# A change to a kernel

A Trainium2 kernel in raw Bass. Each change is traced through the code before it is run; then its result is given, and at the end why.

## The inputs

From the reference program:

~~~python
D_MODEL = 1024
BATCH = 1
SEQ = 512
DEPTH = 1
DEC_BATCH = 1
DEC_SEQ = 32
PAST_LEN = 1024
CHUNK = 64
D_MIX = D_MODEL
D_MLSTM = D_MIX // 2
D_RET = D_MIX - D_MLSTM
H_M = 4
H_R = 4
DH_M = D_MLSTM // H_M
DH_R = D_RET // H_R
D_FF = ((8 * D_MODEL // 3 + 255) // 256) * 256
D_IN = 4 * D_MLSTM + 4 * D_RET + 2 * H_M
ROPE_BASE = 10000.0
EPS = 1e-6
GN_EPS = 1e-5
LOG_GAMMA = np.log(1.0 - 2.0 ** (-5.0 - np.arange(H_R))).astype(np.float32)
kernel_name = "hymba_mlstm_retention_macaron_stream_step"
_drawn_inputs = setup_inputs
def setup_inputs(seed: int = 0) -> dict:
    key = jax.random.key(seed)
    ks = jax.random.split(key, 24)
    nrm = jax.random.normal
    gain = lambda k, d: 1.0 + 0.02 * nrm(k, (DEPTH, d), jnp.float32)
    b_gates = jnp.concatenate([
        0.1 * nrm(ks[10], (DEPTH, H_M), jnp.float32),
        jnp.linspace(3.0, 6.0, H_M, dtype=jnp.float32)[None, :] + 0.1 * nrm(ks[11], (DEPTH, H_M), jnp.float32)], axis=-1)
    return {
        "x_prompt": nrm(ks[0], (BATCH, SEQ, D_MODEL), jnp.float32),
        "x_sample": nrm(ks[1], (DEC_BATCH, DEC_SEQ, D_MODEL), jnp.float32),
        "state_mlstm_C": 0.1 * nrm(ks[2], (DEPTH, DEC_BATCH, H_M, DH_M, DH_M), jnp.float32),
        "state_mlstm_n": 0.1 * nrm(ks[3], (DEPTH, DEC_BATCH, H_M, DH_M), jnp.float32),
        "state_mlstm_m": 0.5 * nrm(ks[4], (DEPTH, DEC_BATCH, H_M), jnp.float32),
        "state_ret_R": 0.1 * nrm(ks[5], (DEPTH, DEC_BATCH, H_R, DH_R, DH_R), jnp.float32),
        "g_ffn1": gain(ks[6], D_MODEL),
        "w_ffn1_gate": nrm(ks[7], (DEPTH, D_MODEL, D_FF), jnp.float32) * D_MODEL ** -0.5,
        "w_ffn1_up": nrm(ks[8], (DEPTH, D_MODEL, D_FF), jnp.float32) * D_MODEL ** -0.5,
        "w_ffn1_down": nrm(ks[9], (DEPTH, D_FF, D_MODEL), jnp.float32) * D_FF ** -0.5,
        "g_mix": gain(ks[12], D_MODEL),
        "w_in": nrm(ks[13], (DEPTH, D_MODEL, D_IN), jnp.float32) * D_MODEL ** -0.5,
        "b_gates": b_gates,
        "g_gn_mlstm": gain(ks[14], D_MLSTM),
        "g_gn_ret": gain(ks[15], D_RET),
        "w_out": nrm(ks[16], (DEPTH, D_MIX, D_MODEL), jnp.float32) * D_MIX ** -0.5,
        "g_ffn2": gain(ks[17], D_MODEL),
        "w_ffn2_gate": nrm(ks[18], (DEPTH, D_MODEL, D_FF), jnp.float32) * D_MODEL ** -0.5,
        "w_ffn2_up": nrm(ks[19], (DEPTH, D_MODEL, D_FF), jnp.float32) * D_MODEL ** -0.5,
        "w_ffn2_down": nrm(ks[20], (DEPTH, D_FF, D_MODEL), jnp.float32) * D_FF ** -0.5,
        "g_final": 1.0 + 0.02 * nrm(ks[21], (D_MODEL,), jnp.float32),
    }
def setup_inputs(seed=0):
    import zlib
    import numpy as np
    out = dict(_drawn_inputs(seed))
    spreads = {}
    factors = {'g_ffn1': 3.336, 'g_gn_mlstm': 8.0, 'g_gn_ret': 7.545, 'g_ffn2': 8.0, 'g_final': 2.743}
    for name, (base, spread) in spreads.items():
        noise = np.random.default_rng([zlib.crc32(name.encode()), seed]).standard_normal(out[name].shape)
        drawn = base * np.exp(spread * noise) if base else spread * noise
        out[name] = __import__('jax').numpy.asarray(drawn.astype(out[name].dtype))
    for name, factor in factors.items():
        out[name] = (out[name] * factor).astype(out[name].dtype)
    return out
~~~

## The kernel

This version passes the check below. Parts that the changes do not touch are left out, as marked.

~~~python
from contextlib import ExitStack
import numpy as np
import concourse.bass as bass
from concourse import mybir
ALU = mybir.AluOpType
ACT = mybir.ActivationFunctionType
F32 = mybir.dt.float32
F32R = mybir.dt.float32r
P = 128
H = 4
EPS = 1e-6
GN_EPS = 1e-5
PAST_LEN = 1024
ROPE_BASE = 10000.0
LOG_GAMMA = np.log(1.0 - 2.0 ** (-5.0 - np.arange(H))).astype(np.float32)
def shape_tables(tp, ts):
# ... lines 17 to 25 left out
    scale = np.float32(P ** -0.5)
    decay = [np.where(diff >= 0, np.exp(lg * np.maximum(diff, 0)), 0).astype(np.float32) * scale for lg in LOG_GAMMA]
    cross = [np.broadcast_to(np.exp(lg * (idx + 1)), (P, P)) for lg in LOG_GAMMA]
    tail = np.stack([np.exp(lg * (P - 1 - idx)) * scale for lg in LOG_GAMMA], 1)
    tail_s = np.stack([np.exp(lg * np.maximum(ts - 1 - idx, 0)) * scale for lg in LOG_GAMMA], 1)
    cols = [np.concatenate([cos, cos]), np.concatenate([sin, -sin]), *decay, *cross, tail, tail_s]
    table = np.ascontiguousarray(np.concatenate(cols, axis=1).astype(np.float32))
    assert table.shape == (P, 2 * t + 8 * P + 8)
    return table
def hybrid_trunk_step(nc, x_prompt, x_sample, state_mlstm_C, state_mlstm_n, state_mlstm_m, state_ret_R,
# ... lines 36 to 39 left out
    TP, D = x_prompt.shape[1], x_prompt.shape[2]
    TS = x_sample.shape[1]
    T = TP + TS
# ... lines 43 to 46 left out
    NC = TP // P
    CH = [slice(c * P, (c + 1) * P) for c in range(NC)] + [slice(TP, T)]
    V1 = P + 1
    assert D == 8 * P and T % 2 == 0 and TH <= 512 and TP == 512 and TS == 32
# ... lines 51 to 98 left out
    STEPS = NP + 2 * DOWNS
# ... lines 100 to 108 left out
        return next(c for c in range(3) if p in PAIRS[c])
# ... lines 110 to 115 left out
    STEP_DOWN = PAIRS[0].stop - 1
# ... lines 117 to 143 left out
    with ExitStack() as ctx:
        at = {"next": -(-nc.sbuf_base // 32) * 32}
        def sb(name, shape, dt=F32):
            handle = nc.alloc_sbuf_tensor_at(name, shape, dt, offset=at["next"])
            at["next"] += -(-int(np.prod(shape[1:])) * 4 // 32) * 32
            return handle
# ... lines 150 to 158 left out
        sq_sum, ident = sum_ident[:, 0:T], sum_ident[:, T:T + P]
# ... lines 160 to 208 left out
        at["next"] = h_region + (STD // 2) * 2 * BLOCKS * TH * 4
        x_hat = sb("x_hat", [P, DT, T])
        x_sum = sb("x_sum", [P, 2, KH, TH])
        gate_s = sb("gate_s", [P, T])
        gate_r = sb("gate_r", [P, T])
        assert at["next"] <= h_op_end
        at["next"] = h_region
        h_raw = sb("h_raw", [P, GROUPS, 2, BLOCKS, TH])
        at["next"] = h_region
        h_hi = sb("h_hi", [P, FIRST_TILES, T], F32R)
        h_lo_region = at["next"]
        h_lo = sb("h_lo", [P, FIRST_TILES, T], F32R)
        assert at["next"] <= h_region + (STD // 2) * 2 * BLOCKS * TH * 4
        at["next"] = h_lo_region
        h_plain = sb("h_plain", [P, FIRST_TILES, T])
        at["next"] = stage_region
        y_hi_m = sb("y_hi_m", [P, H, T], F32R)
        y_lo_m = sb("y_lo_m", [P, H, T], F32R)
        y_ret_region = at["next"]
        y_hi_r = sb("y_hi_r", [P, H, T], F32R)
        y_lo_r = sb("y_lo_r", [P, H, T], F32R)
        y_ret_end = at["next"]
        at["next"] = y_ret_region
        rows = sb("rows", [H, 5, T])
        row_cols = sb("row_cols", [64, T])
# ... lines 234 to 240 stand in the diff
        state_in = sb("state_in", [P, 2 * H, V1])
        state_p = sb("state_p", [P, 2 * H, V1])
        state_s = sb("state_s", [P, 2 * H, V1])
        chain = sb("chain", [P, NC - 1, V1])
        mlstm_only = at["next"]
        weights_arg = sb("weights_arg", [P, T])
        weights = sb("weights", [P, T])
        gate_copy = weights[0:32 + H, :]
        at["next"] = mlstm_only
        rot = sb("rot", [P, 2, T])
        past = sb("past", [P, T])
        q_past = sq_sum
        score_tail = sb("score_tail", [P, T + (NC + 1) * P])
        scores = score_tail[:, 0:T]
        k_tail = score_tail[:, T:T + (NC + 1) * P].rearrange("p (c d) -> p c d", d=P)
        v_tok = sb("v_tok", [P, NC + 1, V1])
        o_tok = sb("o_tok", [P, NC + 1, P])
        gate_act_region = at["next"]
        gate_act = sb("gate_act", [P, T])
        y_f = sb("y_f", [P, T])
        after_y_f = at["next"]
        at["next"] = gate_act_region
        bm_split = sb("bm_split", [H, 2, T], F32R)
# ... lines 264 to 275 stand in the diff
        assert at["next"] <= nc.sbuf_usable_end, (at["next"], nc.sbuf_usable_end, ffn_end, mixer_end)
        I_ROW, F_ROW, E_ROW, LF_ROW, M_ROW = range(5)
        B_ROW, BM_ROW = F_ROW, E_ROW
        M_PREV, M_OUT = 4, 9
        ACT_CHUNKS = (NC - 1, NC)
        COS, SIN, DECAY, CROSS = 0, T, 2 * T, 2 * T + H * P
        TAIL, TAIL_S = CROSS + H * P, CROSS + H * P + H
        row_copy = nc.dram_tensor("row_copy", (H, T), F32, kind="Internal").ap()
        dense = [ctx.enter_context(nc.psum_tensor(f"dense{n}", [P, 2, 512], F32)) for n in range(2)]
        X = ctx.enter_context(nc.psum_tensor("core_banks", [P, 4, 512], F32))
        def bank_of(t):
            for first in T_STD:
                if 0 <= t - first < 2 * STD:
                    return (dense[0], dense[1], X[:, 2:4, :])[(t - first) % 3]
            return dense[(t - (t > T_OUT + 2)) % 2]
        def mixed(c, cols=slice(0, P)):
            b, o = (2, c) if c < 3 else (3, c - 3)
            return X[0:P if c < NC else TS, b, o * V1 + cols.start:o * V1 + cols.stop]
        def out_tile(j):
            return X[:, 2:4, :] if j == 2 else bank_of(T_OUT + j)
        def turned_sample(j):
            d = j // 2
            return (dense[d % 2][0:TS, 1, 0:P] if j % 2 else X[0:TS, d % 2, 0:P])
        def last_turn(c, j):
            m = j - (DT - 2)
            if c == NC:
                return X[0:TS, 1 - m, (2 + m) * P:(3 + m) * P]
            a = 2 * (c % 2) + m
            bank = X[:, 2, :] if c < 2 else X[:, 3, :] if m else dense[1][:, 1, :]
            return bank[:, a * P:(a + 1) * P]
        def end_square(j):
            return sq_sum if j == 0 else rstd[:, :] if j in (DT - 4, DT - 1) else sq[:, :]
        def final_sum(c):
            return dense[0][0:P if c < NC else TS, 0 if c < 2 else 1, c:c + 1]
# ... lines 310 to 315 stand in the diff
            return flat[:, a:a + P]
        def y_hi(kt):
            return (y_hi_m if kt < H else y_hi_r)[:, kt % H, :]
        def y_lo(kt):
            return (y_lo_m if kt < H else y_lo_r)[:, kt % H, :]
        def block_of(buf, n, o):
            q = (2 * (U_DOWN[n] % 4) + o) % 8
            return buf[:, q // 2, KH * (q % 2):KH * (q % 2) + KH, :]
        def source_area(e, a, slots):
            part = w_raw[:, RAW_OF[a // 2], KH * (a % 2):KH * (a % 2 + slots), :] if e else w_src[:, a:a + slots, :, :]
            return part.rearrange("p k m -> p (k m)") if e else part.rearrange("p s k m -> p (s k m)")
        def both_sides(e, o):
            return source_area(e, 2 * SIDES[o][0], 2).rearrange("p (k w) -> p k w", w=2 * P)
        def source(e, o):
            if o in SIDES:
                m = SIDES[o][1]
                return both_sides(e, o)[:, :, m * P:(m + 1) * P]
            return source_area(e, ALONE[o], 1).rearrange("p (k m) -> p k m", m=P)
        def unit_raw(s):
            return in_first[:, :, :] if s == U_IN else w_raw[:, s % RAW, 0:k_tiles(s), :]
        def pair_banks(e):
            return dense[e][:, 0, 0:TH], dense[e][:, 1, 0:TH], X[:, e, 0:TH]
        def x_op(early, late, o):
            return early[:, o, :, :] if o < 3 else late[:, o - 3, :, :]
        def x_source(o):
# ... lines 341 to 400 left out
        table_loaded = sem("table_loaded")
        mixer_consts = sem("mixer_consts")
# ... lines 403 to 469 left out
        def chained(eng, s):
            count = [0]
            def link(ins):
                count[0] += 1
                ins.then_inc(s, 1)
                eng.wait_ge(s, count[0])
            return link
# ... lines 477 to 485 left out
        def _(sp):
            def load_x(c):
                if c == NC - 1:
                    sp.dma_start(x_tok[:, c, 0:D // 2], x_prompt[0, CH[c], 0:D // 2]).then_inc(x_loaded[c], 16)
                    sp.dma_start(x_tok[:, c, D // 2:D], x_prompt[0, CH[c], D // 2:D]).then_inc(x_end_loaded, 16)
                elif c < NC:
                    sp.dma_start(x_tok[:, c, :], x_prompt[0, CH[c], :]).then_inc(x_loaded[c], 16)
# ... lines 493 to 518 left out
            def load_blocks(n, g, quarter):
                e, first, second = g % 2, STEPS * n, STEPS * n + STEP_DOWN + 1
                blocks = ((1, both_sides(e, 1), quarter(0, 0, 2)), (4, source(e, 4), quarter(0, 1)),
                          (5, both_sides(e, 5), quarter(1, 0, 2)))
                for o, out, view in blocks:
                    if g == first:
                        sp.wait_ge(unit_done, U_STD[n] + 1)
                    elif g == first + 1:
# ... lines 527 to 563 left out
            for h in range(2 * H):
# ... lines 565 to 567 left out
                if h == 0:
                    sp.wait_ge(product_done, BLOCKS * STEPS)
                    sp.dma_start(table[:, :], tables[:, :]).then_inc(table_loaded, 16)
# ... lines 571 to 590 left out
            for c in (0, 1, 2, 3, NC):
                sp.wait_ge(y_done[c], Y_PARTS[c])
                if c < NC:
                    sp.dma_start(y_prompt[0, CH[c], :], y_tok[:, c, :]).then_inc(stored, 16)
# ... lines 595 to 598 left out
        def _(pe):
# ... lines 600 to 631 left out
            def norm_sums_of(n):
# ... lines 633 to 636 left out
                else:
                    pe.wait_ge(x_rstd_ready, 1)
                    out = whole(X[:, 0:2, :])
                    for c in range(NC + 1):
                        n_c = P if c < NC else TS
                        last = nc.tensor.transpose(out[:, CH[c]], x_rstd[0:n_c, c:c + 1].broadcast_to([n_c, P]), ident[0:n_c, 0:n_c])
# ... lines 643 to 827 left out
            def turn_out(j):
# ... lines 829 to 831 left out
                for c in range(NC):
                    nc.tensor.transpose(X[:, 2 + j % 2, CH[c]], x_gain[:, j % 2, CH[c]], ident[:, :])
                nc.tensor.transpose(turned_sample(j), x_gain[:, j % 2, TP:T], ident[:, :]).then_inc(out_turned, 1)
            def turn_last(step):
                pe.wait_ge(x_gained, DT - 2 + step + 2)
                pe.wait_ge(out_taken, DT - 2)
                for j in ((DT - 2, DT - 1), (DT - 1,), (DT - 2,))[step]:
                    for c in END_CHUNKS[min(step, 1)]:
                        last = nc.tensor.transpose(last_turn(c, j), x_gain[:, j % 2, CH[c]], ident[:, :])
                last.then_inc(out_turned, 1)
            def sum_last(step):
                pe.wait_ge(last_summed, step + 1)
                for c in END_CHUNKS[step]:
                    last = nc.tensor.matmul(final_sum(c), sq_last[:, 0, CH[c]], ones[:, 0:1], start=True, stop=True)
                last.then_inc(final_sums, 1)
            def turn_dummies(n):
                for _ in range(n):
                    nc.tensor.transpose(X[:, 1, 0:P], ident[:, :], ident[:, :])
# ... lines 850 to 853 left out
            for c, half in X_PIECES:
                if (c, half) == (2, 0):
                    pe.wait_ge(gains_loaded, 16 * 6)
                    nc.tensor.transpose(X[:, 3, 0:5 * DT], gain_rows[:, :], ident[0:5 * DT, 0:5 * DT]).then_inc(gains_moved, 1)
                pe.wait_ge(x_end_loaded if (c, half) == (NC - 1, 1) else x_loaded[c], 16)
                if c == NC:
                    for j in range(SAMPLE_TURNS):
                        last = nc.tensor.transpose(X[:, 2, j * P:(j + 1) * P], x_tok[:, c, j * P:(j + 1) * P], ident[:, :])
                else:
                    if c >= 2:
                        pe.wait_ge(x_taken, X_BY_DVE.index((c - 2, half)) + 1)
                    for k in range(DT // 2):
                        j = half * DT // 2 + k
                        last = nc.tensor.transpose(dense[c % 2][:, half, k * P:(k + 1) * P], x_tok[:, c, j * P:(j + 1) * P],
                                                   ident[:, :])
                last.then_inc(x_moved, 1)
            pe.wait_ge(picks_ready, 1)
            pe.wait_ge(x_summed, X_ORDER.index(NC) + 1)
            nc.tensor.matmul(X[0:TS, 0, 0:1], sample_pick[:, :], x_sums[:, NC:NC + 1], start=True, stop=True)\
                .then_inc(sample_summed, 1)
            turn_dummies(KEEP_WARM)
            ffn(0, 0)
            def p(h, what, cols):
                return projected(h, what)[:, cols]
            def step_scores(h):
                if h >= H:
                    pe.wait_ge(rotated, 2 * (h - H) + 2)
                pe.wait_ge(evicted, T_IN + 4 * h + 3)
                if h:
                    pe.wait_ge(normed, h)
                    pe.wait_ge(normed_act, h)
                else:
# ... lines 886 to 899 stand in the diff
                pe.wait_ge(scores_weighted, h + 1)
                pe.wait_ge(v_ready, h + 1)
                for c in range(NC + 1):
                    b, o = (0, c) if c < 3 else (1, c - 3)
                    last = nc.tensor.matmul(X[:, b, o * V1:(o + 1) * V1], k_tail[:, c, :], v_tok[:, c, :],
                                            start=True, stop=True)
                last.then_inc(updates_done, 1)
            def step_mix(h):
                pe.wait_ge(states_ready, h + 1)
                pe.wait_ge(q_past_ready, h + 1)
                if h == 0:
                    pe.wait_ge(state_loaded, 16 * (2 + H))
                for c in range(NC + 1):
                    b, o = (2, c) if c < 3 else (3, c - 3)
                    out = X[:, b, o * V1:(o + 1) * V1]
                    block = slice(c * P, (c + 1) * P)
                    last = nc.tensor.matmul(out, score_tail[:, block], v_tok[:, c, :], start=True, stop=c == 0)
                    if c:
                        state = chain[:, c - 1, :] if c < NC else state_in[:, h, :]
                        last = nc.tensor.matmul(out, sum_ident[:, block], state, start=False, stop=True)
                last.then_inc(mixed_done, 1)
            def step_turn(h):
                pe.wait_ge(normed, h + 1)
                pe.wait_ge(normed_act, h + 1)
                flat = X[:, 0:2, :].rearrange("p a b -> p (a b)")
                for c in range(NC):
                    nc.tensor.transpose(flat[:, CH[c]], o_tok[:, c, :], ident[:, :])
                nc.tensor.transpose(flat[:, TP:TP + P], o_tok[:, NC, :], ident[:, :]).then_inc(turned, 1)
            def first_rows():
                pe.wait_ge(gate_cols_ready, 1)
                pe.wait_ge(bm_split_ready, 1)
                for out, cols in ((X[:, 2, :], slice(0, TP)), (X[:, 3, 0:TS], slice(TP, T))):
# ... lines 932 to 934 left out
            def gate_columns():
                pe.wait_ge(gate_rows_ready, 1)
                for c in range(NC):
                    nc.tensor.transpose(X[:, 2, c * 64:(c + 1) * 64], row_cols[:, CH[c]], ident[0:64, 0:64])
                nc.tensor.transpose(X[0:TS, 2, NC * 64:(NC + 1) * 64], row_cols[:, TP:T], ident[0:64, 0:64])
# ... lines 940 to 1000 left out
        def _(act):
            link = chained(act, act_step)
            def split_hi(i, s, step):
                if s >= U_END:
                    return
                if s == U_GATE:
                    act.wait_ge(gates_loaded, 16 * 4)
                    act.wait_ge(gate_slots_zeroed, 1)
                    for n in range(2):
                        last = nc.scalar.activation(w_hi[:, s % 4, :, 32 * n:32 * n + H], w_gates[:, :, H * n:H * (n + 1)], ACT.Copy)
# ... lines 1011 to 1025 left out
                nc.scalar.activation(w_hi[:, s % 4, 0:k_tiles(s), :], raw, ACT.Copy).then_inc(w_hi_ready, 1)
# ... lines 1027 to 1030 left out
            def normed_hi(i, j, t, g, step):
# ... lines 1032 to 1034 left out
                nc.scalar.activation(xg_hi[:, j + step * i, :], xT[:, j + step * i, :], ACT.Copy,
                                     scale=gains[:, bass.ds(g + j + step * i, 1)]).then_inc(xg_hi_ready, 1)
            def root(n):
                act.wait_ge(norm_sums, n + 1)
                if n == 0:
                    nc.scalar.activation(rstd[:, :], whole(X[:, 0:2, :]), ACT.Copy).then_inc(rstd_ready, 1)
                    return
                nc.scalar.activation(rstd[:, :].rearrange("p (a b) -> p a b", a=2), X[:, 0:2, 0:TH], ACT.Sqrt, scale=1.0 / D,
# ... lines 1043 to 1056 left out
            def block_to_hi(n, g, o):
# ... lines 1058 to 1070 left out
                nc.scalar.activation(block_of(w_hi, n, o), source(e, o), ACT.Copy).then_inc(block_hi, 1)
# ... lines 1072 to 1076 left out
            def x_to_hi(n, o):
# ... lines 1078 to 1080 left out
                nc.scalar.activation(x_op(x_op_hi, x_late_hi, o), x_source(o), ACT.Copy, scale=-1.0 if o == 6 else 1.0)\
                    .then_inc(x_op_hi_ready, 1)
            def copy_product(n, p, o):
# ... lines 1084 to 1092 left out
                nc.scalar.activation(out, pair_banks(e)[BANK[o]], ACT.Copy).then_inc(product_copied, 1)
            def h_to_hi(n, k, o):
# ... lines 1095 to 1098 left out
                nc.scalar.activation(h_op[:, k % GROUPS, 0, o, :], h_source(k, o), ACT.Copy, scale=-1.0 if o == 6 else 1.0)\
                    .then_inc(h_op_hi_ready, 1)
            def first_to_hi(n, slot):
# ... lines 1102 to 1105 left out
                nc.scalar.activation(h_hi[:, slot, :], h_plain[:, slot, :], ACT.Copy).then_inc(first_h_hi, 1)
# ... lines 1107 to 1112 left out
            def silu_last(n, p, Q):
                act.wait_ge(product_done, BLOCKS * step_of_pair(n, p) + BLOCKS)
                nc.scalar.activation(pair_gate[0][:, TH:T], pair_banks(0)[0], ACT.Silu, scale=-1.0).then_inc(pair_gate_silu, 1)
# ... lines 1116 to 1191 left out
            def times_gain(j):
# ... lines 1193 to 1195 left out
                nc.scalar.activation(x_gain[:, j % 2, :], xT[:, j, :], ACT.Copy,
                                     scale=gains[:, G_FINAL + j:G_FINAL + j + 1]).then_inc(x_gained, 1)
# ... lines 1198 to 1227 left out
            def last_times_gain(j, half, o):
                act.wait_ge(down_taken, BLOCKS * down_index(1, 2, DOWNS - 1) + LAST_ORDER.index(o) + 1)
                act.wait_ge(out_turned, j - 1)
                nc.scalar.activation(x_gain[:, j % 2, HALF_COLS[half]], xT[:, j, HALF_COLS[half]], ACT.Copy,
                                     scale=gains[:, G_FINAL + j:G_FINAL + j + 1]).then_inc(x_gained, 1)
            def last_root(step):
                act.wait_ge(final_sums, step + 1)
                if step:
                    nc.scalar.activation(rms_tok[0:TS, 0, NC:NC + 1], final_sum(NC), ACT.Sqrt, scale=1.0 / D, bias=eps[0:TS, :])
                bank, a = dense[0][:, step, :], 2 * step
                nc.scalar.activation(rms_tok[:, 0, a:a + 2], bank[:, a:a + 2], ACT.Sqrt, scale=1.0 / D, bias=eps[:, :])\
                    .then_inc(final_root, 1)
            def scale_chunk(c, cols):
                act.wait_ge(final_rstd, 1 if c < 2 else 2)
                act.wait_ge(out_taken, DT - 1 if c < 2 else DT + 1)
                nc.scalar.activation(y_tok[:, c, cols], y_tok[:, c, cols], ACT.Copy, scale=rms_tok[:, 1, c:c + 1])\
# ... lines 1244 to 1262 left out
            link(nc.scalar.activation(unused[:, :], eps[:, :], ACT.Square))
# ... lines 1264 to 1275 left out
            nc.scalar.activation(gains[:, :], X[:, 3, 0:5 * DT], ACT.Copy).then_inc(gains_ready, 1)
# ... lines 1277 to 1279 left out
            nc.scalar.activation(xT[:, a:a + DT // 2, CH[c]], dense[c % 2][:, half, :].rearrange("p (k d) -> p k d", d=P), ACT.Copy)\
                .then_inc(x_taken_act, 1)
            def quarter_to_hi(u, q):
                k = slice(q * DT // 4, (q + 1) * DT // 4)
                act.wait_ge(quarter_loaded[u][q], 16)
                nc.scalar.activation(w_hi[:, u, k, :], w_raw[:, u, k, :], ACT.Copy).then_inc(quarter_hi[u], 1)
            quarter_to_hi(0, 0)
            for j in range(DT):
                act.wait_ge(x_taken, len(X_BY_DVE) - (j < DT // 2))
                if j == DT // 2:
                    act.wait_ge(x_taken_act, 1)
                normed_hi(0, j, None, G_FFN1, 0)
                if j == 0:
                    quarter_to_hi(1, 0)
                if j == 1:
                    quarter_to_hi(0, 1)
                    quarter_to_hi(1, 1)
                if j == 3:
                    for u in range(2):
                        act.wait_ge(w_loaded[u], 16)
                        nc.scalar.activation(w_hi[:, u, DT // 2:DT, :], w_raw[:, u, DT // 2:DT, :], ACT.Copy).then_inc(w_hi_ready, 1)
            for n, c in enumerate(X_ORDER[-2:]):
                square_x(len(X_ORDER) - 2 + n, c)
            ffn(0, 0)
            def step_values(h):
                act.wait_ge(scores_done, h + 1)
                if h:
                    act.wait_ge(mixed_done, h)
                if h == 0:
                    act.wait_ge(mixer_consts, 1)
# ... lines 1310 to 1318 stand in the diff
                if h:
                    act.wait_ge(y_ready, h)
                nc.scalar.activation(gate_act[:, :], projected(h, 3), ACT.Sigmoid if h < H else ACT.Silu)\
                    .then_inc(gate_act_ready, 1)
            def step_o(h):
                act.wait_ge(shift_ready, h + 1)
                if h:
                    act.wait_ge(turned, h)
                for c in ACT_CHUNKS:
                    n = P if c < NC else TS
                    last = nc.scalar.activation(o_tok[0:n, c, :], mixed(c), ACT.Identity,
                                                scale=small[0:n, 4, c:c + 1], bias=small[0:n, 5, c:c + 1])
                last.then_inc(normed_act, 1)
            def step_y(h):
                act.wait_ge(y_ready, h + 1)
                nc.scalar.activation(y_hi(h), y_f[:, :], ACT.Copy).then_inc(y_hi_ready, 1)
            def step_weights(h):
                act.wait_ge(arg_ready, h + 1)
                if h:
                    act.wait_ge(scores_weighted, h)
                for c in range(NC + 1):
                    n = P if c < NC else TS
                    last = nc.scalar.activation(weights[0:n, CH[c]], weights_arg[0:n, CH[c]], ACT.Exp,
                                                bias=key_col[0:n, c, h:h + 1])
                last.then_inc(weights_ready, 1)
# ... lines 1344 to 1346 left out
                for c in range(NC + 1):
                    if h:
                        source = row_all[:, h % 2, CH[c]]
                    else:
                        source = X[:, 2, CH[c]] if c < NC else X[:, 3, 0:TS]
                    last = nc.scalar.activation(past[:, CH[c]], source, ACT.Exp, bias=m_prev_all[:, h, c:c + 1])
# ... lines 1353 to 1356 left out
            link(nc.scalar.activation(unused[:, :], eps[:, :], ACT.Exp))
            act.wait_ge(gates_biased, 1)
            link(nc.scalar.activation(rows[:, E_ROW, :], rows[:, F_ROW, :], ACT.Abs))
            link(nc.scalar.activation(rows[:, LF_ROW, :], rows[:, E_ROW, :], ACT.Exp, scale=-1.0))
            nc.scalar.activation(rows[:, E_ROW, :], rows[:, LF_ROW, :], ACT.Ln, bias=ones[0:H, 0:1]).then_inc(gates_ln, 1)
            link(nc.scalar.activation(unused[:, :], eps[:, :], ACT.Exp))
            for h in range(2 * H):
                for u in range(4):
                    if h or u in (1, 3):
                        split_hi(0, U_IN + 4 * h + u + 2, 0)
                    if h == 0 and u == 1:
                        act.wait_ge(mixer_consts, 1)
                        nc.scalar.activation(sel_r[:, :, :], sel[:, :, :], ACT.Copy)
# ... lines 1370 to 1373 left out
                    if h == 0 and u == 2:
                        act.wait_ge(gate_rows_ready, 1)
                        nc.scalar.activation(bm_split[:, 0, :], rows[:, BM_ROW, :], ACT.Copy).then_inc(bm_hi_ready, 1)
                        act.wait_ge(gate_cols_moved, 1)
                        cols = X[:, 2, 0:(NC + 1) * 64].rearrange("p (c q) -> p c q", q=64)
                        nc.scalar.activation(key_col[:, 0:NC, :], cols[:, 0:NC, 0:H], ACT.Copy)
                        nc.scalar.activation(key_col[0:TS, NC, :], cols[0:TS, NC, 0:H], ACT.Copy)
                        nc.scalar.activation(neg_m_exp[:, 0:NC, :], cols[:, 0:NC, 32:32 + H], ACT.Exp)
                        nc.scalar.activation(neg_m_exp[0:TS, NC, :], cols[0:TS, NC, 32:32 + H], ACT.Exp)
                        nc.scalar.activation(m_prev_all[:, :, :], X[:, 3, 0:H * (NC + 1)].rearrange("p (h c) -> p h c", h=H),
                                             ACT.Copy).then_inc(gate_cols_ready, 1)
# ... lines 1385 to 1404 left out
        def _(dve):
            link = chained(dve, dve_step)
# ... lines 1407 to 1812 left out
            for c, half in X_BY_DVE:
                dve.wait_ge(x_moved, X_PIECES.index((c, half)) + 1)
                if c < NC:
                    tiles = dense[c % 2][:, half, :].rearrange("p (k d) -> p k d", d=P)
                    a = half * DT // 2
                    nc.vector.tensor_copy(xT[:, a:a + DT // 2, CH[c]], tiles).then_inc(x_taken, 1)
                else:
                    tiles = X[:, 2, 0:SAMPLE_COLS].rearrange("p (j t q) -> p j q t", t=TS, q=SAMPLE_PARTS)
                    nc.vector.tensor_copy(xT[:, :, CH[c]].rearrange("p (q j) t -> p j q t", j=SAMPLE_TURNS), tiles)\
# ... lines 1822 to 1846 left out
            def take(t, out, scale=None):
                if scale is None:
                    return nc.vector.tensor_tensor(split_cols(out), halves(bank_of(t)), split_cols(rstd[:, :]), ALU.mult)
                return nc.vector.scalar_tensor_tensor(split_cols(out), halves(bank_of(t)), scale, split_cols(rstd[:, :]),
                                                      ALU.mult, ALU.mult)
            def take_rotated(t, n):
# ... lines 1853 to 1857 left out
                nc.vector.tensor_tensor(split_cols(rot[:, 0, :]), tile, split_cols(table[:, COS:COS + T]), ALU.mult)
                for a, b in ((0, 64), (64, 0)):
                    last = nc.vector.tensor_tensor(split_cols(rot[a:a + 64, 1, :]), tile[b:b + 64],
                                                   split_cols(table[b:b + 64, SIN:SIN + T]), ALU.mult)
# ... lines 1862 to 1868 left out
            def gate_rows_start():
                dve.wait_ge(evicted, T_GATE + 1)
                dve.wait_ge(gates_loaded, 16 * 4)
                for a, row in ((1, F_ROW), (0, I_ROW)):
                    part = slice(32 * a, 32 * a + H)
                    link(nc.vector.tensor_tensor(rows[:, row, :], gate_copy[part], rstd[part, :], ALU.mult))
# ... lines 1875 to 1877 left out
                nc.vector.tensor_copy(row_small[:, M_PREV + NC:M_PREV + NC + 1], row_small[:, 2:3])
            def gate_rows_end():
                dve.wait_ge(gates_ln, 1)
                r = lambda n, cols=slice(0, T): rows[:, n, cols]
                link(nc.vector.scalar_tensor_tensor(r(LF_ROW), r(F_ROW), 0.0, r(E_ROW), ALU.min, ALU.subtract))
                nc.vector.tensor_tensor_scan(r(M_ROW, slice(0, TP)), r(LF_ROW, slice(0, TP)), r(I_ROW, slice(0, TP)), 0.0,
                                             ALU.add, ALU.max)
                nc.vector.tensor_tensor_scan(r(M_ROW, CH[NC]), r(LF_ROW, CH[NC]), r(I_ROW, CH[NC]), row_small[:, 2:3],
                                             ALU.add, ALU.max)
                for c in range(NC + 1):
                    n = P if c < NC else TS
                    last = nc.vector.tensor_tensor_scan(r(B_ROW, CH[c]), ones[0:H, 0:n], r(LF_ROW, CH[c]), 0.0, ALU.mult, ALU.add)
                link(last)
                dve.wait_ge(mixer_consts, 1)
                nc.vector.tensor_tensor(r(BM_ROW), r(B_ROW), r(M_ROW), ALU.subtract)
                nc.vector.tensor_tensor(row_cols[0:H, :], r(I_ROW), r(B_ROW), ALU.subtract)
                nc.vector.tensor_scalar(row_cols[32:32 + H, :], r(M_ROW), -1.0, None, ALU.mult)
                nc.vector.tensor_copy(row_small[:, M_PREV + 1:M_PREV + NC], rows[:, M_ROW, P - 1:TP - 1:P])\
                    .then_inc(gate_rows_ready, 1)
                nc.vector.tensor_copy(row_small[:, M_OUT:M_OUT + 1], rows[:, M_ROW, TP - 1:TP])
                nc.vector.tensor_copy(row_small[:, M_OUT + 1:M_OUT + 2], rows[:, M_ROW, T - 1:T])
            def step_scores(h):
                dve.wait_ge(scores_done, h + 1)
                if h:
                    dve.wait_ge(mixed_done, h)
# ... lines 1903 to 1917 stand in the diff
                nc.vector.tensor_copy(v_tok[0:TS, NC, 0:P], X[0:TS, 2, P:2 * P]).then_inc(scores_weighted, 1)
            def step_states(h):
                dve.wait_ge(updates_done, h + 1)
                if h == 0:
                    dve.wait_ge(state_loaded, 16 * (2 + H))
                add = lambda c: X[:, 0 if c < 3 else 1, (c % 3) * V1:(c % 3 + 1) * V1]
                def kept(c, n):
                    if h < H:
                        return past[:, CH[c].stop - 1:CH[c].stop]
                    return float(np.exp(LOG_GAMMA[h - H] * np.float32(n)))
                sample_in = state_in[:, h, :]
                nc.vector.scalar_tensor_tensor(state_s[:, h, :], sample_in, kept(NC, TS), X[:, 1, V1:2 * V1], ALU.mult, ALU.add)
                link(nc.vector.tensor_copy(chain[:, 0, :], add(0)))
                for c in range(1, NC):
                    out = chain[:, c, :] if c < NC - 1 else state_p[:, h, :]
                    last = nc.vector.scalar_tensor_tensor(out, chain[:, c - 1, :], kept(c, P), add(c), ALU.mult, ALU.add)
                    if c < NC - 1:
                        link(last)
                last.then_inc(states_ready, 1)
            def step_norm(h):
                dve.wait_ge(mixed_done, h + 1)
                den, inv, var, root, scale, shift = (small[:, k, :] for k in range(6))
                if h < H:
                    parts = []
                    for a, b, n in ((0, 3, P), (3, 4, P), (4, 5, TS)):
                        total = X[0:n, 2 + a // 3, (a % 3) * V1:(a % 3 + b - a) * V1].rearrange("p (c d) -> p c d", d=V1)[:, :, P]
                        parts.append((den[0:n, a:b], total, neg_m_exp[0:n, a:b, h]))
                    for out, total, floor in parts:
                        nc.vector.scalar_tensor_tensor(out, total, -1.0, floor, ALU.mult, ALU.max)
                for c in range(NC + 1):
                    last = nc.vector.bn_stats(stats[0:P if c < NC else TS, c, :], mixed(c))
                link(last)
# ... lines 1950 to 1952 left out
                for c in range(NC + 1):
                    n = P if c < NC else TS
                    last = nc.vector.bn_aggr(mean_var[0:n, c, :], stats[0:n, c, :])
                link(last)
                if h < H:
                    link(nc.vector.reciprocal(inv, den))
                    link(nc.vector.tensor_tensor(var, mean_var[:, :, 1], inv, ALU.mult))
                    link(nc.vector.tensor_tensor(var, var, inv, ALU.mult))
                    nc.vector.tensor_scalar(var, var, GN_EPS, None, ALU.add).then_inc(var_ready, 1)
                    dve.wait_ge(root_ready, h + 1)
                    link(nc.vector.tensor_tensor(scale, root, inv, ALU.mult))
                else:
                    nc.vector.tensor_scalar(var, mean_var[:, :, 1], GN_EPS, None, ALU.add).then_inc(var_ready, 1)
                    dve.wait_ge(root_ready, h + 1)
                    link(nc.vector.tensor_copy(scale, root))
                nc.vector.scalar_tensor_tensor(shift, mean_var[:, :, 0], -1.0, scale, ALU.mult, ALU.mult).then_inc(shift_ready, 1)
                dve.wait_ge(shift_ready, h + 1)
                for c in range(ACT_CHUNKS[0]):
                    last = nc.vector.tensor_scalar(o_tok[:, c, :], mixed(c), scale[:, c:c + 1], shift[:, c:c + 1],
# ... lines 1972 to 1981 left out
            def step_arg(h):
# ... lines 1983 to 1987 left out
                grid = lambda ap: ap.rearrange("p (c d) -> p c d", c=NC)
                m = mask[:, :].rearrange("p (c d) -> p c d", c=1).broadcast_to([P, NC, P])
                row, row_end = (row_all[:, h % 2, 0:TP], row_all[0:TS, h % 2, TP:T]) if h else (X[:, 2, :], X[0:TS, 3, 0:TS])
                nc.vector.tensor_tensor(grid(weights_arg[:, 0:TP]), grid(row), m, ALU.add)
                nc.vector.tensor_tensor(weights_arg[0:TS, TP:T], row_end, mask[0:TS, 0:TS], ALU.add).then_inc(arg_ready, 1)
# ... lines 1993 to 2043 left out
        def _(pool):
            link = chained(pool, pool_step)
            def triangle(ap, pattern, op, fill, base=0, mult=1):
                return nc.gpsimd.affine_select(out=ap, in_=ap, compare_op=op, fill=fill, base=base, pattern=pattern,
                                               channel_multiplier=mult)
            nc.gpsimd.memset(ones[:, :], 1.0).then_inc(ones_ready, 1)
            link(nc.gpsimd.memset(ident[:, :], 0.0))
            link(nc.gpsimd.memset(x_rstd[:, :], 1.0))
            triangle(ident[:, :], [[-1, P]], ALU.not_equal, 1.0).then_inc(consts_ready, 1)
            nc.gpsimd.memset(eps[:, :], EPS).then_inc(consts_ready, 1)
            link(nc.gpsimd.memset(sample_pick[:, :], 1.0))
            link(triangle(sample_pick[:, :], [[-SAMPLE_PARTS, TS]], ALU.is_ge, 0.0))
            triangle(sample_pick[:, :], [[SAMPLE_PARTS, TS]], ALU.is_ge, 0.0, base=SAMPLE_PARTS - 1, mult=-1).then_inc(picks_ready, 1)
            def add_square(j):
                if j == 0:
                    pool.wait_ge(norm_sums, 2)
                    link(nc.gpsimd.memset(sq_sum[:, :], 0.0))
# ... lines 2061 to 2067 left out
                    pool.wait_ge(end_landed, 16 * ((DT - 5) * n + j - 1))
                nc.gpsimd.dma_start(sq_sum[:, :], sq[:, :], accum_op=ALU.add).then_inc(end_landed, 16)
            def add_blocks(g, quarter):
                e = g % 2
                pool.wait_ge(block_loaded[e][1], 16 * (g // 2 + 1))
                nc.gpsimd.dma_start(source(e, 1), quarter(0, 0), accum_op=ALU.add).then_inc(block_summed[e][1], 16)
                pool.wait_ge(block_loaded[e][4], 16 * (g // 2 + 1))
                nc.gpsimd.dma_start(source(e, 4), quarter(1, 1), accum_op=ALU.add).then_inc(block_summed[e][4], 16)
            def ffn(n, w_gate, w_up, w_down):
                for c in range(3):
                    for p in PAIRS[c]:
                        add_blocks(step_of_pair(n, p), pair_quarter((w_gate, w_up)[p % 2], p))
                    if c:
                        for d in range(DOWNS):
                            add_blocks(step_of_down(n, c, d), down_quarter(w_down, c, d))
                for j in range(1, DT - 4):
                    add_end_square(n, j)
                if n == 0:
                    pool.wait_ge(product_done, BLOCKS * STEP_LAST + 2)
                    nc.gpsimd.memset(w_hi[:, U_GATE % 4, :, :].bitcast(F32), 0.0).then_inc(gate_slots_zeroed, 1)
            link(nc.gpsimd.memset(minus_half[:, :], -0.5))
            pool.wait_ge(x_mean_ready, 2)
            nc.gpsimd.tensor_tensor(x_rstd[:, :], x_rstd[:, :], minus_half[:, :], ALU.pow).then_inc(x_rstd_ready, 1)
            ffn(0, w_ffn1_gate, w_ffn1_up, w_ffn1_down)
            pool.wait_ge(product_done, BLOCKS * STEPS)
# ... lines 2093 to 2098 stand in the diff
            nc.gpsimd.memset(scores[:, TP:T], 0.0)
            nc.gpsimd.memset(k_tail[:, NC, :], 0.0)
            nc.gpsimd.memset(v_tok[:, NC, 0:P], 0.0)
            nc.gpsimd.memset(o_tok[:, NC, :], 0.0)
            nc.gpsimd.memset(neg_m_exp[:, :, :], 1.0)
            nc.gpsimd.memset(v_tok[:, :, P:V1], 1.0)
            nc.gpsimd.memset(small[:, 0, :], 1.0)
            nc.gpsimd.memset(mean_var[:, :, :], 0.0)
            nc.gpsimd.memset(small[:, 6, :], -0.5)
            nc.gpsimd.memset(state_in[:, H:2 * H, P:V1], 0.0).then_inc(mixer_consts, 1)
            def step_q_past(h):
                if h < H:
                    pool.wait_ge(past_ready, h + 1)
                    pool.wait_ge(evicted, T_IN + 4 * h + 1)
                else:
                    pool.wait_ge(rotated, 2 * (h - H) + 1)
                if h:
                    pool.wait_ge(mixed_done, h)
                if h < H:
                    nc.gpsimd.tensor_tensor(q_past[:, :], projected(h, 0), past[:, :], ALU.mult).then_inc(q_past_ready, 1)
                    return
                grid = lambda ap: ap.rearrange("p (c d) -> p c d", c=NC)
                d = CROSS + (h - H) * P
                cross = table[:, d:d + P].rearrange("p (c d) -> p c d", c=1).broadcast_to([P, NC, P])
                nc.gpsimd.tensor_tensor(grid(q_past[:, 0:TP]), grid(projected(h, 0)[:, 0:TP]), cross, ALU.mult)
                nc.gpsimd.tensor_tensor(q_past[:, TP:T], projected(h, 0)[:, TP:T], table[:, d:d + TS], ALU.mult)\
                    .then_inc(q_past_ready, 1)
            def step_root(h):
                pool.wait_ge(var_ready, h + 1)
                nc.gpsimd.tensor_tensor(small[:, 3, :], small[:, 2, :], small[:, 6, :], ALU.pow).then_inc(root_ready, 1)
# ... lines 2129 to 2131 left out
            def spread_row(h):
# ... lines 2133 to 2135 left out
                nc.gpsimd.dma_start(row_all[:, h % 2, :], row_copy[h:h + 1, :].broadcast_to([P, T])).then_inc(row_landed[h % 2], 16)
# ... lines 2137 to 2141 left out
            for h in range(2 * H):
                for u in range(4):
# ... lines 2144 to 2148 left out
                    if h == 1 and u == 3:
                        pool.wait_ge(table_loaded, 16)
                        pool.wait_ge(rstd_ready, 2)
                        nc.gpsimd.tensor_tensor(table[:, COS:COS + T], table[:, COS:COS + T], rstd[:, :], ALU.mult)
                        nc.gpsimd.tensor_tensor(table[:, SIN:SIN + T], table[:, SIN:SIN + T], rstd[:, :], ALU.mult)\
# ... lines 2154 to 2187 left out
~~~

## The check

Each version is built for the chip and then run in the instruction-level simulator with its race detector on. The run must end, and the outputs must be finite and agree with the reference within bounds. A version can fail by a data race, a semaphore race, a deadlock, NaN or inf, wrong values, a read of memory that it has not written, or a refusal by the build. The simulator fills memory that was never written with NaN and refuses most reads of bytes that still belong to an earlier tile.

## Change 1, to the kernel above

~~~diff
--- before.py
+++ after.py
@@ -234,7 +234,13 @@
         sel = sb("sel", [H, H, P])
         assert at["next"] <= y_ret_end
         at["next"] = y_ret_end
+        proj_region = at["next"]
         proj = sb("proj", [P, 2, 4, T])
+        ident_near = sb("ident_near", [P, P])
+        after_ident = at["next"]
+        at["next"] = proj_region
+        proj_wide = sb("proj_wide", [P, 2 * (2 * 4 * T + P) - 3 * T])
+        at["next"] = after_ident
         table = sb("table", [P, tables.shape[1]])
         sel_r = sb("sel_r", [H, H, P], F32R)
         row_all = sb("row_all", [P, 2, T])
@@ -264,12 +270,17 @@
         assert at["next"] <= after_y_f
         at["next"] = after_y_f
         mask = sb("mask", [P, P])
-        key_col = sb("key_col", [P, NC + 1, H])
-        neg_m_exp = sb("neg_m_exp", [P, NC + 1, H])
-        m_prev_all = sb("m_prev_all", [P, H, NC + 1])
-        stats = sb("stats", [P, NC + 1, 6])
-        mean_var = sb("mean_var", [P, NC + 1, 2])
-        small = sb("small", [P, 7, NC + 1])
+        tables_of = {}
+        minis = sb("minis", [P, (NC + 1) * (3 * H + 15)])
+        first = 0
+        for name, inner in (("key_col", H), ("neg_m_exp", H), ("stats", 6), ("mean_var", 2)):
+            tables_of[name] = minis[:, first:first + (NC + 1) * inner].rearrange("p (c a) -> p c a", a=inner)
+            first += (NC + 1) * inner
+        for name, outer in (("m_prev_all", H), ("small", 7)):
+            tables_of[name] = minis[:, first:first + (NC + 1) * outer].rearrange("p (a c) -> p a c", a=outer)
+            first += (NC + 1) * outer
+        key_col, neg_m_exp, m_prev_all = (tables_of[name] for name in ("key_col", "neg_m_exp", "m_prev_all"))
+        stats, mean_var, small = (tables_of[name] for name in ("stats", "mean_var", "small"))
         mixer_end = at["next"]
         at["next"] = max(ffn_end, mixer_end)
         assert U_IN % RAW == 1 and 1 not in RAW_READ
@@ -310,6 +321,12 @@
         SLOT = (3, 1, 2, 0)
         def projected(h, what):
             return proj[:, h % 2, SLOT[what], :]
+        def query_and_ident(h, c):
+            q = (h % 2) * 4 * T + SLOT[0] * T + c * P
+            stride = 2 * 4 * T - q
+            return proj_wide[:, q:q + 2 * stride].rearrange("p (a s) -> p a s", a=2)[:, :, 0:P]
+        KEY_CHUNKS = X[:, 0:2, :].rearrange("p a b -> p (a b)").rearrange("p (c a d) -> p c a d", c=NC, a=2)
+        SCORES_OF, KEYS_OF = KEY_CHUNKS[:, :, 0, :], KEY_CHUNKS[:, :, 1, :]
         def sample_block(h, what):
             flat = proj[:, h % 2, :, :].rearrange("p a t -> p (a t)")
             a = SLOT[what] * T + TP
@@ -886,14 +903,14 @@
                     pe.wait_ge(past_ready, 1)
                 if h:
                     pe.wait_ge(y_ready, h)
+                if h == 0:
+                    pe.wait_ge(mixer_consts, 1)
                 for c in range(NC):
-                    nc.tensor.transpose(X[:, 0, CH[c]], p(h, 1, CH[c]), ident[:, :])
+                    nc.tensor.matmul(KEY_CHUNKS[:, c, :, :], p(h, 1, CH[c]), query_and_ident(h, c), start=True, stop=True)
                 for c in range(NC):
-                    nc.tensor.transpose(X[:, 1, CH[c]], p(h, 2, CH[c]), ident[:, :])
+                    nc.tensor.transpose(X[:, 3, CH[c]], p(h, 2, CH[c]), ident[:, :])
                 nc.tensor.transpose(X[:, 2, 0:P], sample_block(h, 1), ident[:, :])
                 nc.tensor.transpose(X[:, 2, P:2 * P], sample_block(h, 2), ident[:, :])
-                for c in range(NC):
-                    nc.tensor.matmul(X[:, 3, CH[c]], p(h, 1, CH[c]), p(h, 0, CH[c]), start=True, stop=True)
                 nc.tensor.matmul(X[:, 2, 2 * P:2 * P + TS], sample_block(h, 1), p(h, 0, CH[NC]),
                                  start=True, stop=True).then_inc(scores_done, 1)
             def step_updates(h):
@@ -1310,9 +1327,9 @@
                 if h == H:
                     act.wait_ge(table_loaded, 16)
                 if h >= H:
-                    nc.scalar.activation(k_tail[:, 0:NC, :], X[:, 0, :].rearrange("p (c d) -> p c d", c=NC), ACT.Copy,
+                    nc.scalar.activation(k_tail[:, 0:NC, :], KEYS_OF, ACT.Copy,
                                          scale=table[:, TAIL + h - H:TAIL + h - H + 1])
-                nc.scalar.activation(v_tok[:, 0:NC, 0:P], X[:, 1, :].rearrange("p (c d) -> p c d", c=NC), ACT.Copy)\
+                nc.scalar.activation(v_tok[:, 0:NC, 0:P], X[:, 3, :].rearrange("p (c d) -> p c d", c=NC), ACT.Copy)\
                     .then_inc(v_ready, 1)
             def step_gate(h):
                 act.wait_ge(evicted, T_IN + 4 * h + 4)
@@ -1903,15 +1920,15 @@
                 grid = lambda ap: ap.rearrange("p (c d) -> p c d", c=NC)
                 if h < H:
                     dve.wait_ge(weights_ready, h + 1)
-                    nc.vector.tensor_tensor(scores[:, 0:TP], X[:, 3, :], weights[:, 0:TP], ALU.mult)
+                    nc.vector.tensor_tensor(grid(scores[:, 0:TP]), SCORES_OF, grid(weights[:, 0:TP]), ALU.mult)
                     nc.vector.tensor_tensor(scores[0:TS, TP:T], X[0:TS, 2, 2 * P:2 * P + TS], weights[0:TS, TP:T], ALU.mult)
                     keep = grid(weights[:, 0:TP])[:, :, P - 1:P].broadcast_to([P, NC, P])
-                    nc.vector.tensor_tensor(k_tail[:, 0:NC, :], grid(X[:, 0, :]), keep, ALU.mult)
+                    nc.vector.tensor_tensor(k_tail[:, 0:NC, :], KEYS_OF, keep, ALU.mult)
                     nc.vector.tensor_scalar(k_tail[0:TS, NC, :], X[0:TS, 2, 0:P], weights[0:TS, T - 1:T], None, ALU.mult)
                 else:
                     d = DECAY + (h - H) * P
                     decay = table[:, d:d + P].rearrange("p (c d) -> p c d", c=1)
-                    nc.vector.tensor_tensor(grid(scores[:, 0:TP]), grid(X[:, 3, :]), decay.broadcast_to([P, NC, P]), ALU.mult)
+                    nc.vector.tensor_tensor(grid(scores[:, 0:TP]), SCORES_OF, decay.broadcast_to([P, NC, P]), ALU.mult)
                     nc.vector.tensor_tensor(scores[0:TS, TP:T], X[0:TS, 2, 2 * P:2 * P + TS], table[0:TS, d:d + TS], ALU.mult)
                     nc.vector.tensor_scalar(k_tail[0:TS, NC, :], X[0:TS, 2, 0:P],
                                             table[0:TS, TAIL_S + h - H:TAIL_S + h - H + 1], None, ALU.mult)
@@ -2093,6 +2110,8 @@
             pool.wait_ge(w_lo_ready, U_IN + 1)
             link(nc.gpsimd.memset(mask[:, :], 0.0))
             link(triangle(mask[:, :], [[1, P]], ALU.is_ge, -1e30, mult=-1))
+            link(nc.gpsimd.memset(ident_near[:, :], 0.0))
+            link(triangle(ident_near[:, :], [[-1, P]], ALU.not_equal, 1.0))
             link(nc.gpsimd.memset(sel[:, :, :], 1.0))
             link(triangle(sel[:, :, :], [[-1, H], [0, P]], ALU.is_equal, 0.0))
             nc.gpsimd.memset(row_cols[:, :], 0.0)
~~~

### Trace

1. Hunks in order.
- Allocation: `ident_near` [P, P] follows `proj`, and `proj_wide` is an alias starting at `proj_region`. `table` and later buffers move up 512 bytes.
- Small tables: six buffers become views of one `minis`.
- Helpers: `query_and_ident` is a view of `proj_wide`; `KEY_CHUNKS`, `SCORES_OF` and `KEYS_OF` cover X banks 0 and 1.
- PE `step_scores`: a `mixer_consts` wait at h = 0. One 256-column matmul per chunk replaces the key transpose and the score matmul. Values go to bank 3.
- ACT `step_values`: keys come from `KEYS_OF` (banks 0, 1) and values from bank 3.
- DVE `step_scores`: scores come from `SCORES_OF` and keys from `KEYS_OF`.
- Pool: builds `ident_near` before `mixer_consts`.

2. Does `proj_wide` reach the right bytes? T = 544, so `proj` has 2·4·544 = 4352 elements per partition, or 17408 bytes, a multiple of 32. `ident_near` therefore starts at element 4352. `proj_wide` has 2·4480 − 1632 = 7328 elements.
- h = 0, c = 0: q = 3·544 = 1632, stride 2720, slice end 7072, inside 7328.
- h = 0, c = 2: q = 1888, stride 2464, slice end 6816.
- h = 1, c = 3: q = 2176 + 1632 + 384 = 4192, stride 160, slice end 4512.
The stride is at least 160, so `[:, :, 0:P]` is legal. Row a = 0 is the query chunk and row a = 1 always begins at q + stride = 4352. The slice spans `table` bytes, but the final pattern reads none of them. Steps stay within the partition.

3. Who writes `ident_near` before its first read? Pool runs `link(nc.gpsimd.memset(ident_near[:, :], 0.0))` and then `link(triangle(...))`, each waited through `pool_step`. The increment of `mixer_consts` comes later on that queue. PE now has `pe.wait_ge(mixer_consts, 1)` at h = 0, and later heads follow on PE. The Pool memset comes after `product_done, BLOCKS * STEPS` and `w_lo_ready, U_IN + 1`. Which FFN buffers formerly shared these bytes is in lines left out. The printed wait is the one `table`, which held this address before, also used. Pool's chain to `mixer_consts` shows no wait on the mixer scores, so no cycle appears.

4. Is the matmul legal and right? The stationary operand is key chunk [128 features, 128 tokens]; the moving operand is [128, 2, 128]. The result is KᵀQ beside KᵀI, hence scores and turned keys. It writes 256 fp32 columns at c·256: chunks 0 and 1 fill bank 0, and chunks 2 and 3 fill bank 1. None crosses a bank. Each matmul has `start=True` and adds nothing later, so clearing a whole bank's bits, as the Trainium skill's PSUM page describes, destroys no open group. `SCORES_OF` and `KEYS_OF` are [P, 4, 128], matching `grid(...)`, `keep` and `k_tail[:, 0:NC, :]`. Each DVE operation has one PSUM input.

5. Are the small views intact? The first four take 5·(4+4+6+2) = 80 elements and the other two 5·(4+7) = 55. The total is 135 = 5·(12+15). The index order of each view matches its old shape. Padded bytes were 96+96+96+128+64+160 = 640; `minis` takes 544. Net growth is 512 − 96 = 416 bytes. The total cannot be formed from the printed lines.

6. Are the reused banks free when PE writes them? At h ≥ 1, PE waits `normed`, `normed_act` and `y_ready` at h, which cover the mixed outputs in bank 3 and the turned outputs in banks 0 and 1. `step_updates` overwrites banks 0 and 1 after `scores_weighted` and `v_ready`, which cover the readers on DVE and ACT. `step_mix` overwrites bank 3 after those same waits on PE. The writes are ordered against the old reads; concurrent readers remain.

7. Which engines read which bank between `scores_done` and those waits, for h < H? ACT runs only the value copy, from bank 3. DVE reads `SCORES_OF` and `KEYS_OF` in banks 0 and 1, and sample tiles in bank 2. The two engines have disjoint banks for heads 0 to 3.

8. For h ≥ H, take h = 4. ACT waits `scores_done, h + 1` = 5, `mixed_done, h` = 4 and `table_loaded`, then reads `KEYS_OF`: columns 128–255 and 384–511 of both banks 0 and 1, all 128 partitions. DVE waits `scores_done` 5 and `mixed_done` 4. In its `else` branch it issues `tensor_tensor(grid(scores[:, 0:TP]), SCORES_OF, decay...)`: columns 0–127 and 256–383 of the same two banks, all partitions.

Does anything put one before the other? `weights_ready` is waited only when h < H. `v_ready` is incremented after ACT's reads, but its printed waiter is PE. `scores_weighted` is incremented after DVE's reads and waited by PE in `step_updates`; `step_weights` also waits it, but that serves the mLSTM heads' exponentials. So both engines are released by one matmul's increment, with no edge between the two reads. The order of calls in the two head loops is left out; no printed wait inside these functions orders them.

Before the change ACT read bank 0 for keys and bank 1 for values, while DVE read banks 3 and 2. Interleaving scores and keys by chunk removed that separation.

9. Does a read against a read count when the columns are disjoint? The Trainium skill's PSUM page says any two different engines among TensorE, ScalarE and VectorE on one bank and quadrant at once raise `PSUM_COLLISION`, naming a ScalarE read with a VectorE read, disjoint columns included. Bank and quadrant decide it, not address. Heads 4 to 7 all have this pair, and each read covers 512 elements per partition, so overlap is likely whenever both engines are idle at `scores_done`. Whether the simulator reports two reads is not shown by the printed lines.

10. Weighing. Addresses, shapes, the identity's producer and overwrites of the banks all close. The space total is open, though growth is only 416 bytes. The fault found is the unordered ACT and DVE access to X banks 0 and 1 at h ≥ H, a PSUM bank conflict first met at head 4. The forecast is a failure of that kind, with doubt left about whether two reads are reported; otherwise the version would be expected to pass.

Verdict before the run: it fails with a data race (chance of passing: 42 in 100).

### Result

The version read memory that it had not written, or went out of bounds.

~~~text
RuntimeError: Attempt to read data for sbuf tensor proj_wide_98 (id: 55) accessed memory that's potentially conflicting with
  - proj_96 (line 147, 
~~~

## Trying a fix

The refused read is of `proj_wide_98`, whose id is 55. Line 147 belongs to the conflicting owner `proj_96`: it is the allocation call in `sb`. The message is cut after that. Projections are written under the name `proj`, then `query_and_ident` reads those bytes as `proj_wide`, a second allocation started at `proj_region`. Equal addresses do not transfer ownership, so step 2's arithmetic misses this. `ident_near` has the same slip. The line that set it off is `proj_wide = sb(...)`. One allocation must own queries and identity. Padding it to 7328 elements would still overlap `table`. Including `table` gives 4480 + 2120 = 6600, enough if the view starts earlier and picks columns at an offset. `minis` already uses views of one owner and needs no mend.

~~~diff
--- before.py
+++ after.py
@@ -235,12 +235,8 @@
         assert at["next"] <= y_ret_end
         at["next"] = y_ret_end
-        proj_region = at["next"]
-        proj = sb("proj", [P, 2, 4, T])
-        ident_near = sb("ident_near", [P, P])
-        after_ident = at["next"]
-        at["next"] = proj_region
-        proj_wide = sb("proj_wide", [P, 2 * (2 * 4 * T + P) - 3 * T])
-        at["next"] = after_ident
-        table = sb("table", [P, tables.shape[1]])
+        proj_wide = sb("proj_wide", [P, 2 * 4 * T + P + tables.shape[1]])
+        proj = proj_wide[:, 0:2 * 4 * T].rearrange("p (n a t) -> p n a t", n=2, a=4)
+        ident_near = proj_wide[:, 2 * 4 * T:2 * 4 * T + P]
+        table = proj_wide[:, 2 * 4 * T + P:2 * 4 * T + P + tables.shape[1]]
         sel_r = sb("sel_r", [H, H, P], F32R)
         row_all = sb("row_all", [P, 2, T])
@@ -325,5 +321,7 @@
             q = (h % 2) * 4 * T + SLOT[0] * T + c * P
             stride = 2 * 4 * T - q
-            return proj_wide[:, q:q + 2 * stride].rearrange("p (a s) -> p a s", a=2)[:, :, 0:P]
+            skip = min(q, stride - P)
+            first = q - skip
+            return proj_wide[:, first:first + 2 * stride].rearrange("p (a s) -> p a s", a=2)[:, :, skip:skip + P]
         KEY_CHUNKS = X[:, 0:2, :].rearrange("p a b -> p (a b)").rearrange("p (c a d) -> p c a d", c=NC, a=2)
         SCORES_OF, KEYS_OF = KEY_CHUNKS[:, :, 0, :], KEY_CHUNKS[:, :, 1, :]
~~~

Every write and read now goes through one owner. The largest slice ends at 5440, below 6600; both rows still start at the query and at element 4352. The allocation stays 26400 bytes, so later offsets hold. New risks are a left-out use of `proj` or `table` that needs a handle, and a checker that treats the wide stride as a solid span. The unordered ACT and DVE reads of banks 0 and 1 from step 8 remain and may now show. Chance of passing: 66 in 100.

The patched version failed with a data race.

~~~text
PsumBankConflict: PSUM bank conflict (core 0): DVE READ(core_banks) and the earlier Activation READ(core_banks) both use PSUM bank 4, partitions 0-31, and nothing orders them: the earlier instruction is Activation instruction #493 and engine DVE is only synchronized with Activation instructions through #492. Two engines may not access one 2048-byte PSUM bank within the same 32-partition quadrant at the same time, reads included and whether or not their bytes overlap (here partitions 0-127 on Activation and 0-127 on DVE): the bank is one single-ported RAM per partition and the hardware does not arbitrate. On trn2 the NEFF runs to completion and NRT reports TRAINIUM_NC_ERROR_TYPE_PSUM_COLLISION (NRT_EXEC_COMPLETED_WITH_ERR, code 1004), a colliding read can return corrupted data and a colliding Activation or DVE write is mostly dropped; measured for every pairing of a PE write, an Activation read or write and a DVE read or write in one block, clean across quadrants and across banks. Order the two with a semaphore wait, or put them on different banks. (neuron-cc's scheduler fences such p
~~~

### A second try, on top of the first

The ownership refusal is gone, so the first patch held; the message now shows the fault of step 8 that it hid. The two `dense` tensors take banks 0 to 3, so bank 4 is X bank 0. DVE is synchronized only through Activation #492, and #493 is likely the `KEYS_OF` copy for h >= H in `step_values`. DVE's `SCORES_OF` read follows the same `scores_done`. The interleaved banks of change 1 set this off. The message is cut after its advice. A repair needs an edge or one reader for banks 0 and 1. A wait between ACT and DVE could close a cycle through left-out loops. DVE already reads `KEYS_OF` for heads 0 to 3, so it can do so for 4 to 7, ordered by its queue.

~~~diff
--- before.py
+++ after.py
@@ -1325,7 +1325,4 @@
                 if h == H:
                     act.wait_ge(table_loaded, 16)
-                if h >= H:
-                    nc.scalar.activation(k_tail[:, 0:NC, :], KEYS_OF, ACT.Copy,
-                                         scale=table[:, TAIL + h - H:TAIL + h - H + 1])
                 nc.scalar.activation(v_tok[:, 0:NC, 0:P], X[:, 3, :].rearrange("p (c d) -> p c d", c=NC), ACT.Copy)\
                     .then_inc(v_ready, 1)
@@ -1929,4 +1926,5 @@
                     nc.vector.tensor_tensor(grid(scores[:, 0:TP]), SCORES_OF, decay.broadcast_to([P, NC, P]), ALU.mult)
                     nc.vector.tensor_tensor(scores[0:TS, TP:T], X[0:TS, 2, 2 * P:2 * P + TS], table[0:TS, d:d + TS], ALU.mult)
+                    nc.vector.tensor_scalar(k_tail[:, 0:NC, :], KEYS_OF, table[:, TAIL + h - H:TAIL + h - H + 1], None, ALU.mult)
                     nc.vector.tensor_scalar(k_tail[0:TS, NC, :], X[0:TS, 2, 0:P],
                                             table[0:TS, TAIL_S + h - H:TAIL_S + h - H + 1], None, ALU.mult)
~~~

ACT now reads only bank 3 here, and DVE reads banks 0, 1 and 2, for every head. The `scores_weighted` increment follows the moved write on DVE, and PE waits for it before `step_updates`; `mixed_done` guards the old `k_tail`. No semaphore count or wait changes, so no new cycle arises. DVE already reads `TAIL_S` from the same table load. The remaining risk is another conflict in left-out code or a bound on values. Chance of passing: 80 in 100.

The patched version passed the check.

The pass confirms that one owner for the bytes and one reading engine for banks 0 and 1 clear this check; the patched version was not run on a chip. The first patch puts the writes and reads of these bytes under one handle, so it satisfies the checker; the second removes the bank conflict. Together they keep the fused matmul. The key copy of heads 4 to 7 moves from ACT to DVE's queue. The second try names an edge or one reader as the repairs; the message also offers separate banks, which the fused matmul rules out, since it writes scores and keys into one bank. ACT's wait on `table_loaded` at `h == H` stays, although `step_values` no longer reads `table`. That #493 is the key copy is inferred. The cycle feared from a wait between ACT and DVE is a guess at left-out loops; no run tested it.

## Why change 1 failed

Two rules decide the case. The first comes from the check: most reads of bytes that still belong to an earlier tile are refused, this matmul's among them, whatever the offset. Before the change the score matmul's moving operand was `p(h, 0, CH[c])`, which reads through `proj` itself. The printed offsets select the intended bytes and PE waits `mixer_consts`, so for this first failure only the checker objects.

The second comes from the PSUM page and holds on the chip: two engines may not use one bank in the same quadrant at once, two reads included. Separate banks for keys, values and scores kept the readers apart before the change.

On a chip. No chip run of the failing version is shown.

The trace in hindsight. Steps 2 and 3 stopped short; what they state holds, but it does not settle the read. Step 2 asked "Does `proj_wide` reach the right bytes?" and stopped at addresses, which recount correctly. Step 3 asked who writes `ident_near`, but not under which name PE reads it.

The kernel's own model was `sq_sum, ident = sum_ident[:, 0:T], sum_ident[:, T:T + P]`: views of one handle, which `step_mix` reads block by block as `sum_ident`, the last block running from `sq_sum` into `ident`. Step 4 asked "Is the matmul legal and right?" and passed over the same point. Step 10's weighing that, if two reads were not reported, the version "would be expected to pass" is therefore false.

Steps 7, 8 and 9 were the right work on the second fault. The first run stopped before reporting it. Once the names were mended, the next run did report an Activation read against a DVE read, which settles the doubt that step 9 left open. The verdict's data race was real, but it was not the first thing the check met. The patched version does not have it: DVE makes both reads, and ACT keeps bank 3.

To carry over. When a change lays a second allocation over existing buffers to read them with one pattern, check that the bytes were written under the reading handle, or that all names are views of one allocation; matching offsets do not satisfy this checker. When it also interleaves two results in one PSUM bank, check that their readers are one engine, are ordered, or never share a 32-partition quadrant of the bank.
